# A change to a kernel

A Trainium2 kernel in Tile. Each change is traced through the code before it is run; then its result is given, and at the end why.

## The inputs

From the reference program:

~~~python
D_MODEL = 1024
BATCH = 1
SEQ = 512
DEPTH = 1
N_MIXERS = 2
D_FF = 4 * D_MODEL
EPS = 1e-6
GLA_HEADS = 4
GLA_DK = D_MODEL // 2
GLA_DV = D_MODEL
GLA_HEAD_K = GLA_DK // GLA_HEADS
GLA_HEAD_V = GLA_DV // GLA_HEADS
GLA_GATE_RANK = 16
GLA_GATE_NORM = 16.0
GLA_CHUNK = 64
GLA_IN = 2 * GLA_DK + 2 * GLA_DV + GLA_GATE_RANK
FOX_HEADS = 16
FOX_HEAD_DIM = D_MODEL // FOX_HEADS
FOX_BLOCK = 128
FOX_IN = 3 * D_MODEL + FOX_HEADS + D_MODEL
GDN_HEAD_K = 128
GDN_HEAD_V = 128
GDN_HEADS = D_MODEL // GDN_HEAD_V
GDN_CONV = 4
GDN_CHUNK = 64
GDN_QK_DIM = GDN_HEADS * GDN_HEAD_K
GDN_V_DIM = GDN_HEADS * GDN_HEAD_V
GDN_CONV_DIM = 2 * GDN_QK_DIM + GDN_V_DIM
ATT_HEAD_DIM = 128
ATT_HEADS = D_MODEL // ATT_HEAD_DIM
ATT_KV_HEADS = 2
ATT_Q_DIM = ATT_HEADS * ATT_HEAD_DIM
ATT_KV_DIM = ATT_KV_HEADS * ATT_HEAD_DIM
IDX_HEADS = 8
IDX_DIM = 64
TOPK_MAX = 256
Q_BLOCK = 128
ROPE_THETA = 500000.0
ROPE_FRACTION = 4
D_FF_2 = 4 * D_MODEL
_drawn_inputs = setup_inputs
def setup_inputs(seed=0):
    out = dict(first_inputs(seed))
    for name, value in second_inputs(seed + 1).items():
        if name != "x":
            out[name + "_2"] = value
    return out
def setup_inputs(seed=0):
    import zlib
    import numpy as np
    out = dict(_drawn_inputs(seed))
    spreads = {}
    factors = {'norm_mix_g_2': 3.689,
     'gdn_norm_g_2': 7.784,
     'q_norm_g_2': 8.0,
     'k_norm_g_2': 8.0,
     'norm_mlp_g_2': 11.252}
    for name, (base, spread) in spreads.items():
        noise = np.random.default_rng([zlib.crc32(name.encode()), seed]).standard_normal(out[name].shape)
        drawn = base * np.exp(spread * noise) if base else spread * noise
        out[name] = __import__('jax').numpy.asarray(drawn.astype(out[name].dtype))
    for name, factor in factors.items():
        out[name] = (out[name] * factor).astype(out[name].dtype)
    return out
~~~

## The kernel

This version passes the check below. Parts that the changes do not touch are left out, as marked.

~~~python
import numpy as np
from contextlib import ExitStack
import concourse.bass as bass
import concourse.tile as tile
from concourse import mybir
F32 = mybir.dt.float32
F32R = mybir.dt.float32r
BF16 = mybir.dt.bfloat16
U8 = mybir.dt.uint8
I32 = mybir.dt.int32
AF = mybir.ActivationFunctionType
OP = mybir.AluOpType
AX = mybir.AxisListType
PSUM = bass.MemoryType.PSUM
DRAM = bass.MemoryType.DRAM
S, D, F = 512, 1024, 4096
NT = S // 128
EPS = 1e-6
def wview(w, r0, nk, c0, nc_):
    return w[r0:r0 + nk * 128, c0:c0 + nc_].rearrange("(k p) c -> p k c", p=128)
class Ctx:
    def __init__(self, tc, stack, consts):
# ... lines 23 to 25 left out
        self.const = self.enter(tc.tile_pool(name="const", bufs=1))
        self.xp = self.enter(tc.tile_pool(name="xp", bufs=1))
        self.hp = self.enter(tc.tile_pool(name="hp", bufs=1))
        self.wp = self.enter(tc.tile_pool(name="wp", bufs=2))
        self.st = self.enter(tc.tile_pool(name="st", bufs=4))
        self.wk = self.enter(tc.tile_pool(name="wk", bufs=2))
        self.sm = self.enter(tc.tile_pool(name="sm", bufs=4))
        self.ps = self.enter(tc.tile_pool(name="ps", bufs=1, space=PSUM))
        self.dram = self.enter(tc.tile_pool(name="dr", bufs=1, space=DRAM))
        self.hT = (self.hp.tile([128, 8, S], F32R, name="hH"), self.hp.tile([128, 8, S], F32R, name="hL"))
        self.eps = {}
        for f in (1, 4):
            self.eps[f] = self.const.tile([128, 1], F32, name="eps%d" % f)
            nc.vector.memset(self.eps[f], f * EPS)
        nc.scalar.activation(self.const.tile([128, 1], F32, name="warm"), self.eps[1], AF.Sqrt)
        self.c, self.consts = {}, consts
    def load_consts(self, names):
        nc = self.nc
        for name in names:
            ap = self.consts[name]
            if name == "gmask":
                f = self.t2("gm")[:, 0:448]
                nc.gpsimd.dma_start(f, ap.rearrange("p l i -> p (l i)"))
                t = self.const.tile([128, 7, 64], U8, name="c_gmask")
                nc.gpsimd.tensor_copy(t.rearrange("p l i -> p (l i)"), f)
            else:
                t = self.const.tile(list(ap.shape), ap.dtype, name="c_" + name)
                nc.gpsimd.dma_start(t, ap)
            self.c[name] = t
    def psum(self, tag="pp", shape=(128, 512)):
        bufs = {"pp": 2, "pt": 2, "pa": 1, "pi": 1, "pr": 2}[tag]
        return self.ps.tile(list(shape), F32, name=tag, tag=tag, bufs=bufs)
    def gain(self, ap, n, eng=None):
        g = self.st.tile([128, n], F32, name="gain", tag="ws")
        (eng or self.nc.gpsimd).dma_start(g, bass.AP(tensor=ap.tensor, offset=ap.offset, ap=[[0, 128], [1, n]]))
        return g
    def split(self, H, L, src, eng=None):
        self.nc.scalar.activation(H, src, AF.Copy)
        if eng is None:
            self.nc.vector.tensor_sub(L, src, H.bitcast(F32))
        else:
            for k in range(src.shape[1]):
                eng.tensor_sub(L[:, k, :], src[:, k, :], H[:, k, :].bitcast(F32))
    def piece(self, w, r0, c0, n=512, eng=None):
        nc = self.nc
        H = self.wp.tile([128, 8, n], F32R, name="wH", tag="wH")
        L = self.wp.tile([128, 8, n], F32R, name="wL", tag="wL")
        for h in range(4):
            s = self.st.tile([128, 2, n], F32, name="ws", tag="ws")
            nc.sync.dma_start(s, wview(w, r0 + 256 * h, 2, c0, n))
            self.split(H[:, 2 * h:2 * h + 2, :], L[:, 2 * h:2 * h + 2, :], s, eng)
        return H, L
    def mm3(self, out, aH, aL, bH, bL, start, stop):
        m = self.nc.tensor.matmul
        m(out, aH, bH, start=start, stop=False)
        m(out, aL, bH, start=False, stop=False)
        m(out, aH, bL, start=False, stop=stop)
    def nat(self, a, W, t, ks=range(8)):
        (aH, aL), (H, L) = a, W
        p = self.psum("pp")
        for k in ks:
            ts = slice(t * 128, t * 128 + 128)
            self.mm3(p, aH[:, k, ts], aL[:, k, ts], H[:, k, :], L[:, k, :], k == ks[0], k == ks[-1])
        return p
    def nat_steps(self, a, W, t):
        (aH, aL), (H, L) = a, W
        p = self.psum("pp")
        ts = slice(t * 128, t * 128 + 128)
        for k in range(8):
            self.mm3(p, aH[:, k, ts], aL[:, k, ts], H[:, k, :], L[:, k, :], k == 0, k == 7)
            yield p
    def tr(self, a, W, m, p=None, ts=slice(0, S)):
        (aH, aL), (H, L) = a, W
        if p is None:
            p = self.psum("pp")
        for k in range(8):
            ms = slice(m * 128, m * 128 + 128)
            self.mm3(p[:, ts], H[:, k, ms], L[:, k, ms], aH[:, k, ts], aL[:, k, ts], k == 0, k == 7)
        return p
    def rstd(self, ss, n, w=1, f=1, ins=False):
        r = self.sm.tile([128, w], F32, name="rs", tag="rs%d" % w)
        i = self.nc.scalar.activation(r, ss, AF.Sqrt, scale=float(f) / n, bias=self.eps[f])
        self.nc.vector.reciprocal(r, r)
        return (r, i.ins) if ins else r
    def rsqrt(self, x, y, t):
        v = self.nc.vector
        v.tensor_scalar(t.bitcast(I32), x.bitcast(I32), 1, None, op0=OP.logical_shift_right)
        v.tensor_scalar(y.bitcast(I32), t.bitcast(I32), -1.0, 1597463007.0, op0=OP.mult, op1=OP.add)
        for _ in range(3):
            v.tensor_mul(t, y, y)
            v.scalar_tensor_tensor(t, t, -0.5, x, op0=OP.mult, op1=OP.mult)
            v.scalar_tensor_tensor(y, t, 1.5, y, op0=OP.add, op1=OP.mult)
    def sumsq(self, src, n, ss=None):
        if ss is None:
            ss = self.sm.tile([128, 1], F32, name="ss", tag="ss")
            j = self.wk.tile([128, 1024], BF16, name="junk", tag="t2", bufs=5)
        else:
            j = self.wk.tile([128, 256], BF16, name="junk2", bufs=1)
        self.nc.scalar.activation(j[:, :n], src, AF.Square, accum_out=ss)
        return ss
    def t2(self, name):
        return self.wk.tile([128, 512], F32, name=name, tag="t2", bufs=5)
    def xtile(self, t):
        return self.xp.tile([128, D], F32, name="x%d" % t, tag="x%d" % t)
    def to_T(self, src, t, b):
        nc, dst = self.nc, self.hT
        p = self.psum("pt")
        for j in range(4):
            nc.tensor.transpose(p[:, j * 128:j * 128 + 128], src[:, j * 128:j * 128 + 128], self.c["ident"])
        ks, ts = slice(4 * b, 4 * b + 4), slice(t * 128, t * 128 + 128)
        pv = p.rearrange("p (j t) -> p j t", j=4)
        self.split(dst[0][:, ks, ts], dst[1][:, ks, ts], pv)
    def norm_T(self, x, gain, t):
        r = self.rstd(self.sumsq(x, D), D)
        xn = []
        for j in (slice(0, 512), slice(512, 1024)):
            xn.append(self.t2("xn"))
            self.nc.vector.scalar_tensor_tensor(xn[-1], x[:, j], r, gain[:, j], op0=OP.mult, op1=OP.mult)
        for b in range(2):
            self.to_T(xn[b], t, b)
def gla(C, x_in, P, done):
    tc, nc = C.tc, C.nc
    hT = C.hT
# ... lines 149 to 151 left out
    with tc.tile_pool(name="gla", bufs=1) as G:
        w_in = P["l0_w_in"]
        def w2k(name, tag):
            return G.tile([128, 4, 128], F32, name=name, tag=tag, bufs={"X": 4, "c2": 14}[tag])
# ... lines 156 to 164 left out
        wup = G.tile([16, 512], F32, name="wup")
        nc.gpsimd.dma_start(wup, P["l0_w_gk_up"])
        bgk = C.const.tile([128, 4], F32, name="bgk")
        nc.gpsimd.dma_start(bgk, P["l0_b_gk"].rearrange("(h p) -> p h", p=128))
        gon = G.tile([128, 256], F32, name="gon")
        ap = P["l0_g_onorm"]
        nc.gpsimd.dma_start(gon, bass.AP(tensor=ap.tensor, offset=ap.offset, ap=[[0, 128], [1, 256]]))
        C.load_consts([n for n in C.consts if n != "ident"])
        gs = C.st.tile([128, 8, 128], F32, name="ws", tag="ws")
        nc.sync.dma_start(gs, wview(w_in, 0, 8, 2960, 128))
        gH = C.wp.tile([128, 8, 128], F32R, name="wH", tag="wH")
        gL = C.wp.tile([128, 8, 128], F32R, name="wL", tag="wL")
# ... lines 177 to 180 left out
        glow = G.tile([16, S], F32, name="glow")
# ... lines 182 to 210 left out
        rg = G.tile([128, NT, D], F32, name="rg")
        def gate(p, j, t):
            r = rg[:, t, j * 512:j * 512 + 512]
            nc.scalar.activation(r, p, AF.Tanh, scale=0.5)
            nc.vector.scalar_tensor_tensor(r, r, 1.0, p, op0=OP.add, op1=OP.mult)
            r2 = r.rearrange("p (h v) -> p h v", h=2)
            nc.gpsimd.tensor_mul(r2, r2, gon[:, None, :].to_broadcast([128, 2, 256]))
        def steps():
            for t in range(NT):
                for p in C.nat_steps(hT, Wv, t):
                    yield
                nc.scalar.activation(v[t][:, 512:1024], p, AF.Copy)
            for j in range(2):
                W = C.piece(w_in, 0, 2048 + 512 * j, eng=nc.gpsimd)
                for t in range(NT):
                    for p in C.nat_steps(hT, W, t):
                        yield
                    gate(p, j, t)
        fill = steps()
        filled = [0]
        def filler(n):
            for _ in range(n):
                filled[0] += 1
                next(fill, None)
        acc = [w2k("acc", "c2") for h in range(4)]
        qe, kn = [], []
        eb = G.tile([128, 4, 4], F32, name="eb")
        def halves(x, l):
            return x.rearrange("p c (n o s) -> p c n o s", o=2, s=1 << l)
        def exponents(h, l):
            s = 1 << l
            bl = halves(b[h], l)
            ref = bl[:, :, :, 0, s - 1:s].to_broadcast([128, 4, 64 // s, s])
            X = w2k("X", "X")
            Xl = halves(X, l)
            nc.vector.tensor_sub(Xl[:, :, :, 0, :], ref, bl[:, :, :, 0, :])
            nc.vector.tensor_sub(Xl[:, :, :, 1, :], bl[:, :, :, 1, :], ref)
            nc.scalar.activation(X, X, AF.Exp, scale=1.0 / 16.0)
            return X
        def factors(X, h, l):
            Xl = halves(X, l)
            for o, src in ((0, k), (1, q)):
                nc.vector.tensor_mul(Xl[:, :, :, o, :], Xl[:, :, :, o, :], halves(src[h], l)[:, :, :, o, :])
# ... lines 254 to 266 left out
        def place(p, h, l):
            n, s = 64 >> l, 1 << l
            if l > 4:
                for i in range(n):
                    ks = slice(2 * s * i, 2 * s * i + s)
                    nc.scalar.activation(halves(acc[h], l)[ks, :, i, 1, :],
                                         p.rearrange("p (c n s) -> p c n s", c=4, s=s)[ks, :, i, :], AF.Copy)
                return
            m = C.c["gmask"][:, l, :].rearrange("p (n s) -> p n s", s=s)
            nc.vector.copy_predicated(halves(acc[h], l)[:, :, :, 1, :],
                                      m[:, None].to_broadcast([128, 4, 64 // s, s]),
                                      p.rearrange("p (c n s) -> p c n s", c=4, s=s))
        def diagonal(h):
            p = C.psum("pa")
            for c in range(NT):
                nc.tensor.matmul(p[:, c * 128:c * 128 + 128], k[h][:, c, :], q[h][:, c, :], start=True, stop=True)
            nc.vector.tensor_mul(acc[h], p.rearrange("p (c i) -> p c i", c=4),
                                 C.c["ident"][:, None, :].to_broadcast([128, 4, 128]))
# ... lines 285 to 319 left out
        Wo = [C.piece(P["l0_w_out"], 0, 0), C.piece(P["l0_w_out"], 0, 512)]
        st = G.tile([128, 4, 256], F32, name="state")
        x1 = []
        def recur(c):
            ss = C.sm.tile([128, 4], F32, name="ss4", tag="ss4")
# ... lines 325 to 371 left out
def mlp(C, x, w1, w2, done):
    tc, nc = C.tc, C.nc
    hT = C.hT
    with tc.tile_pool(name="mlp", bufs=14) as M:
        def up(qn):
            u = []
            for j in range(2):
                W = C.piece(w1, 0, qn * 1024 + j * 512)
# ... lines 380 to 384 left out
                for m in range(4):
# ... lines 386 to 388 left out
                    H = M.tile([128, 512], F32R, name="uH")
                    L = M.tile([128, 512], F32R, name="uL")
# ... lines 391 to 396 left out
        def down(qn, u):
            for j in range(2):
                H, L = C.piece(w2, qn * 1024, j * 512)
                for t in range(NT):
                    p = C.psum("pp")
                    ts = slice(t * 128, t * 128 + 128)
                    for k in range(8):
                        C.mm3(p, u[k][0][:, ts], u[k][1][:, ts], H[:, k, :], L[:, k, :], k == 0, k == 7)
                    xs = x[t][:, j * 512:j * 512 + 512]
                    nc.vector.tensor_add(xs, p, xs)
                    if qn == 3:
                        done(t, j)
# ... lines 409 to 413 left out
FILL = -3.4028235e38
NEG = -3.0e38
class Hybrid:
    def __init__(self, C, P, H):
        self.C, self.P, self.H = C, P, H
# ... lines 419 to 421 left out
        def bc(name, ap, n, pool=H):
            t = pool.tile([128, n], F32, name=name)
            nc.gpsimd.dma_start(t, bass.AP(tensor=ap.tensor, offset=ap.offset, ap=[[0, 128], [1, n]]))
            return t
        self.bc = bc
        self.gg = bc("gg", P["gdn_norm_g_2"], 128)
        self.al = H.tile([128, 2], F32, name="al")
# ... lines 429 to 434 left out
        self.cw = H.tile([128, 4, 24], F32, name="cw")
        nc.vector.tensor_scalar(self.cw.rearrange("p j b -> p (j b)"), p[:, 0:96], 0.5, None, op0=OP.mult)
        self.m = [None] * NT
    def h512(self, t, w):
        return t.rearrange("p (h d) -> p h d", d=w)
    def small(self):
        C, nc, H = self.C, self.nc, self.H
        s1 = C.st.tile([128, 8, 128], F32, name="ws", tag="ws")
        nc.sync.dma_start(s1, wview(self.w, 0, 8, 6160, 128))
        s2 = C.st.tile([128, 8, 16], F32, name="ws", tag="ws")
        nc.sync.dma_start(s2, wview(self.w, 0, 8, 4096, 16))
        gH, gL = (self.A.tile([128, 8, 128], F32R, name="gw", tag="sm", bufs=2) for _ in range(2))
# ... lines 447 to 450 left out
        self.T = self.A.tile([128, S], F32, name="T")
# ... lines 452 to 455 left out
        self.sN = self.A.tile([128, NT, 128], F32, name="sN")
        nc.vector.tensor_copy(self.sN.rearrange("p t c -> p (t c)"), p)
        self.iw = H.tile([128, NT, 8], F32, name="iw")
        nc.vector.tensor_scalar(self.iw, self.sN[:, :, 104:112], 8.0 ** -0.5 * 64.0 ** -0.5, None, op0=OP.mult)
    def decays(self):
        C, nc, H = self.C, self.nc, self.H
        T = p = self.T
# ... lines 463 to 477 left out
        self.gcd = C.dram.tile([8, 512], F32, name="gcd")
        nc.gpsimd.dma_start(self.gcd[:, :], T[g8, :])
        gl = H.tile([128, 4], F32, name="gl")
        nc.vector.tensor_copy(gl[g8, :], T[g8, :].rearrange("p (c t) -> p c t", c=4)[:, :, 127])
        gld = C.dram.tile([1, 32], F32, name="gld")
        nc.gpsimd.dma_start(gld.rearrange("o (h c) -> (o h) c", h=8), gl[g8, :])
        glb = H.tile([128, 8, 4], F32, name="glb")
# ... lines 485 to 489 left out
        self.gc = H.tile([128, NT, 8], F32, name="gc")
        nc.vector.tensor_copy(self.gc, pv[:, :, 64:72])
        self.beta = H.tile([128, NT, 8], F32, name="beta")
        nc.vector.tensor_scalar(self.beta, pv[:, :, 96:104], 0.5, 0.5, op0=OP.mult, op1=OP.add)
        self.egc = H.tile([128, NT, 8], F32, name="egc")
        nc.scalar.activation(self.egc, self.gc, AF.Exp)
        nc.vector.tensor_scalar(self.egc, self.egc, -1.0, None, op0=OP.mult)
        self.edl = H.tile([128, NT, 8], F32, name="edl")
        nc.vector.tensor_sub(self.edl, glb.rearrange("p h c -> p c h"), self.gc)
        nc.scalar.activation(self.edl, self.edl, AF.Exp)
        self.egl = H.tile([128, 8, 4], F32, name="egl")
        nc.scalar.activation(self.egl, glb, AF.Exp)
    def rope(self, x, cos, sin, half, eng):
        nh = x.shape[1]
        a = self.A.tile([128, 8, 2, half], F32, name="ra%d" % half, tag="ra", bufs=1)[:, 0:nh]
        b = self.A.tile([128, 8, 2, half], F32, name="rb%d" % half, tag="rb", bufs=1)[:, 0:nh]
        x2 = x[:, :, 0:2 * half].rearrange("p h (o d) -> p h o d", o=2)
        eng.tensor_mul(a, x2, cos[:, None, None, :].to_broadcast([128, nh, 2, half]))
        for o in range(2):
            eng.tensor_mul(b[:, :, o, :], x2[:, :, 1 - o, :], sin[:, o:o + 1, :].to_broadcast([128, nh, half]))
        eng.tensor_add(x2, a, b)
    def rope_i(self, x, t):
        self.rope(x, self.C.c["cosi"][:, t, :], self.C.c["sini"][:, t, :, :], 8, self.nc.vector)
    def rope_a(self, x, t):
        self.rope(x, self.C.c["cosa"][:, t, :], self.C.c["sina"][:, t, :, :], 16, self.nc.vector)
    def index_q(self, W, t):
        C, nc = self.C, self.nc
        if t == 1:
            self.iqT = self.A.tile([128, 4, S], F32, name="iqT", tag="q8", bufs=2)
        x = self.A.tile([128, 512], F32, name="nq", bufs=2)
        nc.scalar.activation(x, C.nat(C.hT, W, t), AF.Copy)
        self.rope_i(self.h512(x, 64), t)
        p = C.psum("pt")
        for j in range(4):
            nc.tensor.transpose(p[:, j * 128:j * 128 + 128], x[:, j * 128:j * 128 + 128], C.c["ident"])
        nc.scalar.activation(self.iqT[:, :, t * 128:t * 128 + 128], p.rearrange("p (j t) -> p j t", j=4), AF.Copy)
    def index_k(self):
        C, nc = self.C, self.nc
        self.ikT = self.A.tile([128, S], F32, name="ikT")
        p = C.psum("pt")
        for t in range(NT):
            x = self.A.tile([128, 2, 64], F32, name="ik", bufs=2)
            nc.vector.tensor_copy(x[:, 0, :], self.sN[:, t, 0:64])
            self.rope_i(x[:, 0:1, :], t)
            nc.vector.tensor_copy(x[:, 1, :], x[:, 0, :])
            nc.tensor.transpose(p[:, t * 128:t * 128 + 128], x.rearrange("p a d -> p (a d)"), C.c["ident"])
        nc.scalar.activation(self.ikT, p, AF.Copy)
    def score(self, t):
        C, nc = self.C, self.nc
        n = t * 128 + 128
        w = self.A.tile([128, S], F32, name="score", bufs=3)[:, 0:n]
        for h in range(8):
# ... lines 542 to 545 left out
            r = self.A.tile([128, S], F32, name="ir", bufs=2)[:, 0:n]
# ... lines 547 to 554 left out
    def select(self, t, w):
        C, nc = self.C, self.nc
        n = t * 128 + 128
        for _ in range(16):
            m8 = C.sm.tile([128, 8], F32, name="m8", tag="m8")
            nc.vector.max(m8, w)
            nc.vector.match_replace(w, m8, w, FILL)
            yield
        mb = self.A.tile([128, S], BF16, name="mb", tag="mb%d" % t)[:, 0:n]
        nc.vector.tensor_scalar(mb, w, FILL, -1.0e30, op0=OP.not_equal, op1=OP.mult)
        self.mb[t] = mb
    def headnorm(self, p, nh, gain, t, out, c0):
        C, nc = self.C, self.nc
        n = nh * 128
        pv = self.h512(p[:, 0:n], 128)
        x = self.A.tile([128, 512], F32, name="nq", bufs=2)
        xv = self.h512(x[:, 0:n], 128)
        ss = C.sm.tile([128, 4], F32, name="ss4", tag="ss4")
# ... lines 573 to 583 left out
    def att_kv(self, W, t):
        C, nc = self.C, self.nc
        if t == 0:
            self.KT = self.A.tile([128, 2, S], F32, name="KT")
            self.V = self.A.tile([128, NT, 256], F32, name="V")
        p = C.nat(C.hT, W, t)
        nc.scalar.activation(self.V[:, t, :], p[:, 256:512], AF.Copy)
        self.headnorm(p, 2, self.kg, t, self.KT, 0)
    def att_q(self, W, kv, t):
        C = self.C
        if t == 0:
            self.QT[kv] = self.A.tile([128, 4, S], F32, name="QT", tag="q8", bufs=2)
        self.headnorm(C.nat(C.hT, W, t), 4, self.qg, t, self.QT[kv], 0)
    def attend(self, t, kv):
        C, nc = self.C, self.nc
        n = t * 128 + 128
        sc = 128.0 ** -0.5
        sums = C.sm.tile([128, 4], F32, name="sums", tag="sums")
        po = C.psum("pi")
        for j in range(4):
            p = C.psum("pr")
            nc.tensor.matmul(p[:, 0:n], self.QT[kv][:, j, t * 128:t * 128 + 128], self.KT[:, kv, 0:n], start=True, stop=True)
            se = self.A.tile([128, 2, S], F32, name="sm", tag="sm", bufs=2)
            s, e = se[:, 0, 0:n], se[:, 1, 0:n]
            mx = C.sm.tile([128, 1], F32, name="mx", tag="mx")
# ... lines 609 to 617 left out
        r = C.sm.tile([128, 4], F32, name="rsum", tag="rsum")
# ... lines 619 to 625 left out
    def gate_first(self, W, t):
        C = self.C
        self.m[t] = C.xtile(t)
        self.nc.scalar.activation(self.m[t][:, 0:512], C.nat(C.hT, W, t), AF.Copy, scale=0.5)
    def gate_second(self, W, t):
        C, nc = self.C, self.nc
        g = self.A.tile([128, 512], F32, name="nq", bufs=2)
        nc.scalar.activation(g, C.nat(C.hT, W, t), AF.Tanh, scale=0.5)
        ms = self.m[t][:, 512:1024]
        nc.vector.scalar_tensor_tensor(ms, g, 1.0, ms, op0=OP.add, op1=OP.mult)
    def conv(self, p, blk, out):
        nc = self.nc
        w = self.cw
        u = self.C.t2("u")
        nc.scalar.activation(u, p, AF.Copy)
        nc.scalar.activation(out, p, AF.Copy, scale=w[:, 3, blk:blk + 1])
        for d in (1, 2, 3):
            nc.vector.scalar_tensor_tensor(out[:, d:], u[:, 0:S - d], w[:, 3 - d, blk:blk + 1], out[:, d:],
                                           op0=OP.mult, op1=OP.add)
        nc.scalar.activation(u, out, AF.Tanh)
        nc.vector.scalar_tensor_tensor(out, u, 1.0, out, op0=OP.add, op1=OP.mult)
    def to_nat(self, xT, tag="pt"):
        p = self.C.psum(tag)
        for c in range(NT):
            cs = slice(c * 128, c * 128 + 128)
            self.nc.tensor.transpose(p[:, cs], xT[:, cs], self.C.c["ident"])
        return p
    def sq4(self, p, ss):
        for c in range(NT):
            self.C.sumsq(p[:, c * 128:c * 128 + 128], 128, ss[:, c:c + 1])
    def g2(self, name, bufs):
        return self.B.tile([128, S], F32, name=name, tag=name, bufs=bufs)
    def bcol(self, c):
        return c[:, :, None].to_broadcast([128, NT, 128])
    def gdn_decay(self, h):
        C, nc = self.C, self.nc
        gcb = C.t2("gcb")
        nc.sync.dma_start(gcb, self.gcd[h:h + 1, :].to_broadcast([128, S]))
        Dm = self.g2("qk", 4)
        for t in range(NT):
            cs = slice(t * 128, t * 128 + 128)
            nc.vector.scalar_tensor_tensor(Dm[:, cs], gcb[:, cs], self.gc[:, t, h:h + 1], C.c["dmask"],
                                           op0=OP.subtract, op1=OP.min)
        nc.scalar.activation(Dm, Dm, AF.Exp)
        qd = self.g2("qd", 4)
        nc.scalar.activation(qd, gcb, AF.Exp)
        return dict(qk=Dm, qd=qd, h=h)
    def gdn_k(self, p, hd):
        C, nc = self.C, self.nc
        h = hd["h"]
        kT = hd["kT"] = self.g2("kT", 4)
        self.conv(p, 8 + h, kT)
        pA = C.psum("pa")
        for t in range(NT):
            cs = slice(t * 128, t * 128 + 128)
            nc.tensor.matmul(pA[:, cs], kT[:, cs], kT[:, cs], start=True, stop=True)
        pn = self.to_nat(kT)
        c = hd["c"] = self.B.tile([128, 2, 4], F32, name="cc", bufs=5)
        self.sq4(pn, c[:, 0])
        nc.vector.tensor_scalar(c[:, 0], c[:, 0], EPS, None, op0=OP.add)
        nc.vector.reciprocal(c[:, 1], c[:, 0])
        nc.vector.tensor_mul(c[:, 1], c[:, 1], self.beta[:, :, h])
        AT = hd["AT"] = self.AT[h // 2 % 2][:, 512 * (h % 2):512 * (h % 2) + 512]
        for t in range(NT):
            cs = slice(t * 128, t * 128 + 128)
            nc.vector.scalar_tensor_tensor(AT[:, cs], pA[:, cs], c[:, 1, t:t + 1], hd["qk"][:, cs],
                                           op0=OP.mult, op1=OP.mult)
        kd = hd["kd"] = self.g2("kd", 4)
        for t in range(NT):
            cs = slice(t * 128, t * 128 + 128)
            nc.scalar.activation(kd[:, cs], pn[:, cs], AF.Copy, scale=self.edl[:, t, h:h + 1])
    def gdn_q(self, p, hd):
        C, nc = self.C, self.nc
        qT = C.t2("qT")
        self.conv(p, hd["h"], qT)
        pQ = C.psum("pa")
        for t in range(NT):
            cs = slice(t * 128, t * 128 + 128)
            nc.tensor.matmul(pQ[:, cs], hd["kT"][:, cs], qT[:, cs], start=True, stop=True)
        nc.vector.tensor_mul(hd["qk"], pQ, hd["qk"])
        nc.gpsimd.tensor_mul(hd["qd"], qT, hd["qd"])
        self.sq4(self.to_nat(qT), self.ssq[:, hd["h"]])
    def gdn_v(self, p, hd):
        C, nc = self.C, self.nc
        vT = C.t2("vT")
        self.conv(p, 16 + hd["h"], vT)
        y = C.sm.tile([128, 4], F32, name="ny", tag="ny")
        x = hd["c"][:, 0]
        C.rsqrt(x, y, C.sm.tile([128, 4], F32, name="nt", tag="nt"))
        nc.vector.tensor_mul(y, y, x)
        bv = hd["bv"] = self.g2("bv", 4)
        nc.vector.tensor_mul(self.h512(bv, 128), self.h512(self.to_nat(vT), 128), self.bcol(y))
    def substitute(self, pair):
        C, nc, B = self.C, self.nc, self.B
        eng = nc.vector
        da = C.dram.tile([32, 32, 32], F32, name="da", tag="da", bufs=2)
        AT = self.AT[pair[0]["h"] // 2 % 2].rearrange("p (c t) -> p c t", c=8)
        for b in range(4):
            bs = slice(32 * b, 32 * b + 32)
            nc.sync.dma_start(da[8 * b:8 * b + 8].rearrange("c j i -> j c i"), AT[bs, :, bs])
        blk = self.blk[pair[0]["h"] // 2 % len(self.blk)]
        nc.sync.dma_start(blk.rearrange("p j i -> p (j i)"),
                          da.rearrange("b j i -> b (j i)")[None].to_broadcast([4, 32, 1024]))
        T, tmp, Uo = self.T3
        eng.tensor_copy(T, C.c["eye8"])
        for j in range(31):
            n = 31 - j
            eng.tensor_mul(tmp[:, 0:n], blk[:, j, j + 1:, None].to_broadcast([128, n, 8]),
                           T[:, j:j + 1, :].to_broadcast([128, n, 8]))
            eng.tensor_sub(T[:, j + 1:], T[:, j + 1:], tmp[:, 0:n])
        eng.tensor_copy(Uo, T.rearrange("p i c -> p c i"))
        du = C.dram.tile([32, 4, 8, 32], F32, name="du", tag="du", bufs=2)
        nc.sync.dma_start(du.rearrange("b o k i -> o b (k i)"), Uo.rearrange("p k i -> p (k i)"))
        U = self.U[pair[0]["h"] // 2 % len(self.U)]
        for b in range(4):
            bs = slice(32 * b, 32 * b + 32)
            nc.sync.dma_start(U[bs, :, bs], du[8 * b:8 * b + 8].rearrange("c o k i -> (o k) c i"))
        for i, hd in enumerate(pair):
            hd["U"] = U[:, 4 * i:4 * i + 4, :]
    def invert(self, hd):
        C, nc, B = self.C, self.nc, self.B
        AT = self.h512(hd["AT"], 128)
        U = hd["U"]
        pi = ("pi", "pa")[hd["h"] % 2]
        p = C.psum(pi)
        for c in range(4):
            nc.tensor.transpose(p[:, c * 128:c * 128 + 128], U[:, c, :], C.c["ident"])
        Tm = B.tile([128, S], F32, name="Tm", bufs=2)
# ... lines 754 to 756 left out
        a = [slice(32 * b, 32 * b + 32) for b in range(4)]
        p = C.psum(pi)
        pv = p[:, 0:128].rearrange("p (c k) -> p c k", c=4)
        for c in range(4):
            m(pv[a[1], c], AT[a[0], c, a[1]], Tm[a[0], c, a[0]], start=True, stop=True)
            m(pv[a[3], c], AT[a[2], c, a[3]], Tm[a[2], c, a[2]], start=True, stop=True)
        Q = self.Q[hd["h"] % 2]
# ... lines 764 to 779 left out
        Q = self.Q[hd["h"] % 2]
# ... lines 781 to 786 left out
    def recur(self, hd, c):
        C, nc, B = self.C, self.nc, self.B
        h = hd["h"]
        if c == 0:
            hd["st"] = B.tile([128, 128], F32, name="st", bufs=3)
            hd["o"] = self.g2("o", 2)
        st = hd["st"]
        cs = slice(c * 128, c * 128 + 128)
        p = C.psum("pr")
        if c:
            nc.tensor.matmul(p[:, 0:128], hd["kT"][:, cs], st, start=True, stop=True)
            y = B.tile([128, 128], F32, name="y", bufs=2)
            nc.vector.scalar_tensor_tensor(y, p[:, 0:128], self.egc[:, c, h:h + 1], hd["bv"][:, cs],
                                           op0=OP.mult, op1=OP.add)
        else:
            y = hd["bv"][:, cs]
        nc.tensor.matmul(p[:, 128:256], hd["U"][:, c, :], y, start=True, stop=True)
        v2 = B.tile([128, 128], F32, name="v2", bufs=2)
        nc.scalar.activation(v2, p[:, 128:256], AF.Copy, scale=hd["c"][:, 1, c:c + 1])
        if c < NT - 1:
            nc.tensor.matmul(p[:, 384:512], hd["kd"][:, cs], v2, start=True, stop=True)
        po = p[:, 256:384]
        nc.tensor.matmul(po, hd["qk"][:, cs], v2, start=True, stop=(c == 0))
        if c:
            nc.tensor.matmul(po, hd["qd"][:, cs], st, start=False, stop=True)
        if c == 0:
            nc.vector.tensor_copy(st, p[:, 384:512])
# ... lines 814 to 816 left out
        C.sumsq(po, 128, self.sso[:, h, c:c + 1])
        nc.vector.tensor_copy(hd["o"][:, cs], po)
    def zgate(self, W, j, t):
        C, nc = self.C, self.nc
        js = slice(512 * j, 512 * j + 512)
        p = C.nat(C.hT, W, t)
        Z = C.t2("Z")
        nc.scalar.activation(Z, p, AF.Tanh, scale=0.5)
        nc.vector.scalar_tensor_tensor(Z, Z, 1.0, p, op0=OP.add, op1=OP.mult)
        zv = self.h512(Z, 128)
        nc.gpsimd.tensor_mul(zv, zv, self.gg[:, None, :].to_broadcast([128, 4, 128]))
        nc.sync.dma_start(self.zd[t][:, js], Z)
    def agate(self, W, j, t):
        C, nc = self.C, self.nc
        js = slice(512 * j, 512 * j + 512)
        Z = C.t2("Zl")
        nc.sync.dma_start(Z, self.zd[t][:, js])
        g = C.t2("ga")
        nc.scalar.activation(g, C.nat(C.hT, W, t), AF.Tanh, scale=0.5)
        nc.vector.scalar_tensor_tensor(Z, g, 1.0, Z, op0=OP.add, op1=OP.mult)
        return Z
    def outnorm(self, j):
        C, nc = self.C, self.nc
        hs = slice(4 * j, 4 * j + 4)
        f = self.B.tile([128, 3, 4, NT], F32, name="f", bufs=2)
        x, y = f[:, 0], f[:, 1]
        nc.vector.tensor_scalar(x, self.ssq[:, hs], EPS, 128.0 * 128.0 * EPS, op0=OP.add, op1=OP.mult)
        nc.vector.tensor_add(x, x, self.sso[:, hs])
        nc.vector.tensor_scalar(x, x, 16.0 / 128.0, None, op0=OP.mult)
        C.rsqrt(x, y, f[:, 2])
        return y
    def merge(self, j, t, y, Z, last):
        C, nc = self.C, self.nc
        js = slice(512 * j, 512 * j + 512)
        a = C.t2("am")
        nc.sync.dma_start(a, self.ad[t][:, js])
        o = C.t2("om")
        n = 512 - 128 * len(last)
        nc.sync.dma_start(o[:, 0:n], self.od[t][:, 512 * j:512 * j + n])
        for h in range(4):
            hs = slice(h * 128, h * 128 + 128)
            src = o[:, hs] if h * 128 < n else last[h - n // 128]["o"][:, t * 128:t * 128 + 128]
            nc.vector.scalar_tensor_tensor(o[:, hs], src, y[:, h, t:t + 1], Z[:, hs], op0=OP.mult, op1=OP.mult)
        nc.vector.tensor_add(o, o, a)
        C.to_T(o, t, j)
    def piece2(self, c0, c1):
        C, nc = self.C, self.nc
        H = C.wp.tile([128, 8, 512], F32R, name="wH", tag="wH")
        L = C.wp.tile([128, 8, 512], F32R, name="wL", tag="wL")
        for j, c in ((0, c0), (1, c1)):
            for h in range(2):
                s = C.st.tile([128, 4, 256], F32, name="ws", tag="ws")
                nc.sync.dma_start(s, wview(self.w, 512 * h, 4, c, 256))
                d = (slice(None), slice(4 * h, 4 * h + 4), slice(256 * j, 256 * j + 256))
                C.split(H[d], L[d], s, nc.gpsimd)
        return H, L
    def gdn(self):
        C, nc, hT, w = self.C, self.nc, self.C.hT, self.w
        x = [C.xtile(t) for t in range(NT)]
        self.AT = x[1:3]
        self.blk = [x[3].rearrange("p (j i) -> p j i", j=32)]
        self.T3 = [x[0][:, 256 * i:256 * i + 256].rearrange("p (a b) -> p a b", b=b) for i, b in enumerate((8, 8, 32))]
        self.Q = [x[0][:, 768:1024].rearrange("p (a b) -> p a b", b=64), self.B.tile([128, 4, 64], F32, name="Q")]
        self.od = C.dram.tile([NT, 128, D], F32, name="od")
        self.ssq = self.H.tile([128, 8, 4], F32, name="ssq")
        self.sso = self.H.tile([128, 8, 4], F32, name="sso")
        self.zd = C.dram.tile([NT, 128, D], F32, name="zd")
        self.U = [self.B.tile([128, 2 * NT, 128], F32, name="U%d" % i) for i in range(2)]
# ... lines 885 to 889 left out
        def proj(s):
            i = order.index(s)
            if i % 2 == 0:
                Wq[i // 2] = self.piece2(*[cols[n[0]] + 256 * int(n[1]) for n in order[i:i + 2]])
            return (C.tr(hT, Wq[i // 2], 2 * (i % 2) + j) for j in range(2))
        hd = {}
        def pair(g):
            return hd[2 * g], hd[2 * g + 1]
        def R(g):
            for x in pair(g):
                self.invert(x)
            for c in range(NT):
                for x in pair(g):
                    self.recur(x, c)
            if g < 3:
                for x in pair(g):
                    h = x["h"]
                    nc.sync.dma_start(self.od[:, :, h * 128:h * 128 + 128].rearrange("c p d -> p c d"),
                                      self.h512(x["o"], 128))
        def K(g):
            for h in (2 * g, 2 * g + 1):
                hd[h] = self.gdn_decay(h)
            for p, x in zip(proj("k%d" % g), pair(g)):
                self.gdn_k(p, x)
            self.substitute(pair(g))
        def Q(g):
            for p, x in zip(proj("q%d" % g), pair(g)):
                self.gdn_q(p, x)
        def V(g):
            for p, x in zip(proj("v%d" % g), pair(g)):
                self.gdn_v(p, x)
        def gates(c):
            return C.piece(w, 0, c, eng=nc.gpsimd)
        def Z(j, *ts):
            for t in ts:
                self.zgate(Wz[j], j, t)
        def G(*ts):
            for t in ts:
                nc.sync.dma_start(self.zd[t][:, 0:512], self.agate(W, 0, t))
        Wz = {}
        K(0)
        Wz[0] = gates(3072)
        Z(0, 0, 1)
        K(1)
        Z(0, 2, 3)
        Q(0)
        V(0)
        R(0)
        K(2)
        Wz[1] = gates(3584)
        Z(1, 0, 1)
        Q(1)
        Z(1, 2, 3)
        V(1)
        R(1)
        K(3)
        Q(2)
        W = gates(6232)
        G(0, 1)
        V(2)
        R(2)
        G(2, 3)
        Q(3)
        V(3)
        with self.tc.high_priority():
            R(3)
        W = gates(6744)
        Wo = [C.piece(self.P["w_out_2"][0], 0, 512 * j) for j in range(2)]
        y = [self.outnorm(j) for j in range(2)]
        out = []
        for t in range(NT):
            out.append(C.xtile(t))
            nc.gpsimd.dma_start(out[t], self.xd[t])
            self.merge(1, t, y[1], self.agate(W, 1, t), pair(3))
            z = C.t2("Zm")
            nc.sync.dma_start(z, self.zd[t][:, 0:512])
            self.merge(0, t, y[0], z, [])
        for j in range(2):
            for t in range(NT):
                xs = out[t][:, j * 512:j * 512 + 512]
                nc.vector.tensor_add(xs, C.nat(hT, Wo[j], t), xs)
                if j:
                    self.done(out[t], t)
        return out
    def run(self):
        C, nc, tc = self.C, self.nc, self.tc
        w, hT = self.w, C.hT
        with tc.tile_pool(name="att", bufs=1) as self.A:
            self.qg = self.bc("qg", self.P["q_norm_g_2"], 128, self.A)
            self.kg = self.bc("kg", self.P["k_norm_g_2"], 128, self.A)
            self.QT, self.mb = [None, None], [C.c["cmask"], None, None, None]
            W = C.piece(w, 0, 5648)
            Wk = C.piece(w, 0, 5136)
            for f, X, t in ((self.index_q, W, 1), (self.index_q, W, 2), (self.att_kv, Wk, 0), (self.att_kv, Wk, 1),
                            (self.index_q, W, 3), (self.att_kv, Wk, 2)):
                f(X, t)
            self.small()
            self.att_kv(Wk, 3)
            self.index_k()
            def columns(c):
                return C.piece(w, 0, c, eng=nc.gpsimd)
            sc = [None] + [self.score(t) for t in range(1, NT)]
            def rounds():
                for t in range(1, NT):
                    yield from self.select(t, sc[t])
            sel = rounds()
            def select(n):
                for _ in range(n):
                    next(sel, None)
            select(4)
            Wq, Wg = columns(4112), columns(7256)
            for q, t in ((1, 0), (1, 1), (0, 0), (1, 2), (0, 1), (1, 3), (0, 2), (0, 3)):
                if q:
                    self.att_q(Wq, 0, t)
                else:
                    self.gate_first(Wg, t)
                select(4)
            Wq, Wg = columns(4624), columns(7768)
            for t in range(NT):
                self.att_q(Wq, 1, t)
                select(4)
            with tc.issue_after(self.sqrt):
                for t in range(NT):
                    nc.scalar.activation(self.m[t][:, 0:512], self.m[t][:, 0:512], AF.Tanh)
                for kv in range(2):
                    for t in range(NT):
                        self.attend(t, kv)
                    if not kv:
                        self.decays()
                for t in range(NT):
                    self.gate_second(Wg, t)
            self.ad = C.dram.tile([NT, 128, D], F32, name="ad")
            for t in range(NT):
                nc.sync.dma_start(self.ad[t], self.m[t])
        with tc.tile_pool(name="gdn", bufs=1) as self.B:
            return self.gdn()
        return self.o
def hybrid(C, x, P, done):
    with C.tc.tile_pool(name="hy", bufs=1) as H:
        return hybrid_in(C, x, P, H, done)
def hybrid_in(C, x, P, H, done):
    nc = C.nc
    xd = C.dram.tile([NT, 128, D], F32, name="xd")
    for t in range(NT):
        nc.gpsimd.dma_start(xd[t], x[t])
    hy = Hybrid(C, P, H)
    hy.xd, hy.done = xd, done
    return hy.run()
def rope_consts(rot):
    half = rot // 2
    inv = (500000.0 ** (-np.arange(0, rot, 2, dtype=np.float32) / np.float32(rot)).astype(np.float64)).astype(np.float32)
    ang = np.arange(S, dtype=np.float32)[:, None] * inv[None, :]
    c, s = np.cos(ang), np.sin(ang)
    c = c.reshape(NT, 128, half).transpose(1, 0, 2)
    s = np.stack([-s, s], 1).reshape(NT, 128, 2, half).transpose(1, 0, 2, 3)
    return np.ascontiguousarray(c), np.ascontiguousarray(s)
def gla_masks():
    j = np.arange(128)[:, None]
    out = np.zeros((128, 7, 64), np.float32)
    for l in range(7):
        s = 1 << l
        n, r = np.divmod(np.arange(64), s)
        out[:, l, :] = (j // (2 * s) == n[None, :]) & (j % (2 * s) < s)
    return out
# ... lines 1054 to 1066 left out
def kernel_body(tc, out, consts, P):
    nc = tc.nc
    with ExitStack() as stack:
        C = Ctx(tc, stack, consts)
        def norm_for(gain):
            g = []
            def done(x, t):
                if not g:
                    g.append(C.gain(P[gain], D))
                C.norm_T(x, g[0], t)
            return done
        x = gla(C, P["x"], P, norm_for("l0_norm_ffn"))
        fin, mix = [], []
        def after_first(t, j):
            if j == 0:
                return
            if not fin:
                fin.append(C.gain(P["final_norm"], D))
                mix.append(C.gain(P["norm_mix_g_2"], D))
            xt = x[t]
            r = C.rstd(C.sumsq(xt, D), D)
            nc.vector.scalar_tensor_tensor(xt, xt, r, fin[0], op0=OP.mult, op1=OP.mult)
            C.norm_T(xt, mix[0], t)
# ... lines 1090 to 1092 left out
        def store(t, j):
            js = slice(j * 512, j * 512 + 512)
            nc.sync.dma_start(ov[:, t, js], x[t][:, js])
        mlp(C, x, P["w_mlp_up_2"][0], P["w_mlp_down_2"][0], store)
_INS = ["x", "l0_norm_mix", "l0_w_in", "l0_w_gk_up", "l0_b_gk", "l0_g_onorm", "l0_w_out", "l0_norm_ffn",
        "l0_w_ff1", "l0_w_ff2", "final_norm", "norm_mix_g_2", "w_in_2", "conv_w_2", "a_log_2", "dt_bias_2",
        "gdn_norm_g_2", "q_norm_g_2", "k_norm_g_2", "w_out_2", "norm_mlp_g_2", "w_mlp_up_2", "w_mlp_down_2"]
def kernel(**inputs):
# ... lines 1101 to 1104 left out
    def dram(name, a):
        arrays[name] = a = np.ascontiguousarray(a)
        return nc.dram_tensor(name, a.shape, mybir.dt.from_np(a.dtype), kind="ExternalInput").ap()
    P = {n: dram(f"in_{n}_dram", inputs[n]) for n in _INS}
    consts = {n: dram(f"const_{n}", a) for n, a in host_consts().items()}
    out = nc.dram_tensor("out_0_dram", (1, S, D), F32, kind="ExternalOutput").ap()
# ... lines 1111 to 1115 left out
~~~

## The check

Each version is built for the chip and then run in the instruction-level simulator with its race detector on. The run must end, and the outputs must be finite and agree with the reference within bounds. A version can fail by a data race, a semaphore race, a deadlock, NaN or inf, wrong values, a read of memory that it has not written, or a refusal by the build. The simulator fills memory that was never written with NaN and refuses most reads of bytes that still belong to an earlier tile. Tile gives a tile its slot at its first write; tiles of one tag take their slots in the order in which the code first writes them, while other ready work may be reordered; a deadlock over slots is found when the kernel is built. The race detector takes semaphore waits and drains, with what follows from them, as order. Queue order serves between TensorE's matmuls and transposes, except in the row-tile case below; on another engine it does not order a compute instruction's write after an earlier compute instruction's read, whatever the distance. It also counts as data races, when nothing orders them, two engines on one PSUM bank and 32-partition quadrant, reads included; two matmuls from different row tiles of one tiling mode into one bank and quadrant; and two Pool instructions in which different Q7 cores both read or both write the same 16 partitions, the cores being counted from each operand's start partition. A wait on an engine's compute instruction covers its earlier compute instructions. Most reads of SBUF or PSUM bytes last written under another tensor's name are refused, padding included.

## Change 1, to the kernel above

~~~diff
--- before.py
+++ after.py
@@ -80,12 +80,13 @@
         m(out, aH, bH, start=start, stop=False)
         m(out, aL, bH, start=False, stop=False)
         m(out, aH, bL, start=False, stop=stop)
-    def nat(self, a, W, t, ks=range(8)):
+    def nat(self, a, W, t, ks=range(8), p=None):
         (aH, aL), (H, L) = a, W
-        p = self.psum("pp")
+        if p is None:
+            p = self.psum("pp")
         for k in ks:
             ts = slice(t * 128, t * 128 + 128)
-            self.mm3(p, aH[:, k, ts], aL[:, k, ts], H[:, k, :], L[:, k, :], k == ks[0], k == ks[-1])
+            self.mm3(p, aH[:, k, ts], aL[:, k, ts], H[:, k, :], L[:, k, :], k == 0, k == 7)
         return p
     def nat_steps(self, a, W, t):
         (aH, aL), (H, L) = a, W
@@ -688,8 +689,9 @@
         AT = hd["AT"] = self.AT[h // 2 % 2][:, 512 * (h % 2):512 * (h % 2) + 512]
         for t in range(NT):
             cs = slice(t * 128, t * 128 + 128)
-            nc.vector.scalar_tensor_tensor(AT[:, cs], pA[:, cs], c[:, 1, t:t + 1], hd["qk"][:, cs],
-                                           op0=OP.mult, op1=OP.mult)
+            i = nc.vector.scalar_tensor_tensor(AT[:, cs], pA[:, cs], c[:, 1, t:t + 1], hd["qk"][:, cs],
+                                               op0=OP.mult, op1=OP.mult)
+        hd["AT_ins"] = i.ins
         kd = hd["kd"] = self.g2("kd", 4)
         for t in range(NT):
             cs = slice(t * 128, t * 128 + 128)
@@ -702,7 +704,7 @@
         for t in range(NT):
             cs = slice(t * 128, t * 128 + 128)
             nc.tensor.matmul(pQ[:, cs], hd["kT"][:, cs], qT[:, cs], start=True, stop=True)
-        nc.vector.tensor_mul(hd["qk"], pQ, hd["qk"])
+        hd["qk_ins"] = nc.vector.tensor_mul(hd["qk"], pQ, hd["qk"]).ins
         nc.gpsimd.tensor_mul(hd["qd"], qT, hd["qd"])
         self.sq4(self.to_nat(qT), self.ssq[:, hd["h"]])
     def gdn_v(self, p, hd):
@@ -715,17 +717,19 @@
         nc.vector.tensor_mul(y, y, x)
         bv = hd["bv"] = self.g2("bv", 4)
         nc.vector.tensor_mul(self.h512(bv, 128), self.h512(self.to_nat(vT), 128), self.bcol(y))
-    def substitute(self, pair):
-        C, nc, B = self.C, self.nc, self.B
-        eng = nc.vector
-        da = C.dram.tile([32, 32, 32], F32, name="da", tag="da", bufs=2)
+    def blocks_out(self, pair):
+        C, nc = self.C, self.nc
+        da = pair[0]["da"] = C.dram.tile([32, 32, 32], F32, name="da", tag="da", bufs=2)
         AT = self.AT[pair[0]["h"] // 2 % 2].rearrange("p (c t) -> p c t", c=8)
         for b in range(4):
             bs = slice(32 * b, 32 * b + 32)
             nc.sync.dma_start(da[8 * b:8 * b + 8].rearrange("c j i -> j c i"), AT[bs, :, bs])
-        blk = self.blk[pair[0]["h"] // 2 % len(self.blk)]
-        nc.sync.dma_start(blk.rearrange("p j i -> p (j i)"),
-                          da.rearrange("b j i -> b (j i)")[None].to_broadcast([4, 32, 1024]))
+    def blocks_in(self, pair):
+        self.nc.sync.dma_start(self.blk.rearrange("p j i -> p (j i)"),
+                               pair[0]["da"].rearrange("b j i -> b (j i)")[None].to_broadcast([4, 32, 1024]))
+    def substitute(self, pair):
+        C, nc, blk = self.C, self.nc, self.blk
+        eng = nc.vector
         T, tmp, Uo = self.T3
         eng.tensor_copy(T, C.c["eye8"])
         for j in range(31):
@@ -826,10 +830,11 @@
         zv = self.h512(Z, 128)
         nc.gpsimd.tensor_mul(zv, zv, self.gg[:, None, :].to_broadcast([128, 4, 128]))
         nc.sync.dma_start(self.zd[t][:, js], Z)
-    def agate(self, W, j, t):
+    def agate(self, W, j, t, Z=None):
         C, nc = self.C, self.nc
         js = slice(512 * j, 512 * j + 512)
-        Z = C.t2("Zl")
+        if Z is None:
+            Z = C.t2("Zl")
         nc.sync.dma_start(Z, self.zd[t][:, js])
         g = C.t2("ga")
         nc.scalar.activation(g, C.nat(C.hT, W, t), AF.Tanh, scale=0.5)
@@ -845,7 +850,7 @@
         nc.vector.tensor_scalar(x, x, 16.0 / 128.0, None, op0=OP.mult)
         C.rsqrt(x, y, f[:, 2])
         return y
-    def merge(self, j, t, y, Z, last):
+    def merge(self, j, t, y, Z, last=()):
         C, nc = self.C, self.nc
         js = slice(512 * j, 512 * j + 512)
         a = C.t2("am")
@@ -858,7 +863,7 @@
             src = o[:, hs] if h * 128 < n else last[h - n // 128]["o"][:, t * 128:t * 128 + 128]
             nc.vector.scalar_tensor_tensor(o[:, hs], src, y[:, h, t:t + 1], Z[:, hs], op0=OP.mult, op1=OP.mult)
         nc.vector.tensor_add(o, o, a)
-        C.to_T(o, t, j)
+        return o
     def piece2(self, c0, c1):
         C, nc = self.C, self.nc
         H = C.wp.tile([128, 8, 512], F32R, name="wH", tag="wH")
@@ -874,7 +879,7 @@
         C, nc, hT, w = self.C, self.nc, self.C.hT, self.w
         x = [C.xtile(t) for t in range(NT)]
         self.AT = x[1:3]
-        self.blk = [x[3].rearrange("p (j i) -> p j i", j=32)]
+        self.blk = x[3].rearrange("p (j i) -> p j i", j=32)
         self.T3 = [x[0][:, 256 * i:256 * i + 256].rearrange("p (a b) -> p a b", b=b) for i, b in enumerate((8, 8, 32))]
         self.Q = [x[0][:, 768:1024].rearrange("p (a b) -> p a b", b=64), self.B.tile([128, 4, 64], F32, name="Q")]
         self.od = C.dram.tile([NT, 128, D], F32, name="od")
@@ -911,7 +916,10 @@
                 hd[h] = self.gdn_decay(h)
             for p, x in zip(proj("k%d" % g), pair(g)):
                 self.gdn_k(p, x)
-            self.substitute(pair(g))
+            self.blocks_out(pair(g))
+        def solve(g, after):
+            with self.tc.issue_after(after):
+                self.substitute(pair(g))
         def Q(g):
             for p, x in zip(proj("q%d" % g), pair(g)):
                 self.gdn_q(p, x)
@@ -925,51 +933,69 @@
                 self.zgate(Wz[j], j, t)
         def G(*ts):
             for t in ts:
-                nc.sync.dma_start(self.zd[t][:, 0:512], self.agate(W, 0, t))
+                nc.sync.dma_start(self.zd[t][:, 0:512], self.merge(0, t, y0, self.agate(W, 0, t)))
         Wz = {}
         K(0)
+        self.blocks_in(pair(0))
         Wz[0] = gates(3072)
         Z(0, 0, 1)
         K(1)
+        solve(0, hd[3]["AT_ins"])
         Z(0, 2, 3)
         Q(0)
+        self.blocks_in(pair(1))
         V(0)
         R(0)
         K(2)
+        solve(1, hd[4]["AT_ins"])
         Wz[1] = gates(3584)
         Z(1, 0, 1)
         Q(1)
         Z(1, 2, 3)
+        self.blocks_in(pair(2))
         V(1)
         R(1)
+        y0 = self.outnorm(0)
         K(3)
+        solve(2, hd[7]["AT_ins"])
         Q(2)
         W = gates(6232)
-        G(0, 1)
+        G(0)
         V(2)
+        self.blocks_in(pair(3))
+        G(1)
         R(2)
-        G(2, 3)
         Q(3)
+        solve(3, hd[6]["qk_ins"])
         V(3)
         with self.tc.high_priority():
             R(3)
+        G(2, 3)
         W = gates(6744)
-        Wo = [C.piece(self.P["w_out_2"][0], 0, 512 * j) for j in range(2)]
-        y = [self.outnorm(j) for j in range(2)]
+        Wo = C.piece(self.P["w_out_2"][0], 0, 0)
+        Zs = []
+        for t in range(NT):
+            Zs.append(self.agate(W, 1, t, self.g2(("kd", "bv")[t % 2], 4)))
+            om = C.t2("om")
+            nc.sync.dma_start(om, self.zd[t][:, 0:512])
+            C.to_T(om, t, 0)
+        y1 = self.outnorm(1)
+        ps = [C.psum(n) for n in ("pp", "pp", "pa", "pi")]
+        for t in range(NT):
+            C.nat(hT, Wo, t, range(4), ps[t])
         out = []
         for t in range(NT):
             out.append(C.xtile(t))
             nc.gpsimd.dma_start(out[t], self.xd[t])
-            self.merge(1, t, y[1], self.agate(W, 1, t), pair(3))
-            z = C.t2("Zm")
-            nc.sync.dma_start(z, self.zd[t][:, 0:512])
-            self.merge(0, t, y[0], z, [])
-        for j in range(2):
-            for t in range(NT):
-                xs = out[t][:, j * 512:j * 512 + 512]
-                nc.vector.tensor_add(xs, C.nat(hT, Wo[j], t), xs)
-                if j:
-                    self.done(out[t], t)
+            C.to_T(self.merge(1, t, y1, Zs[t], pair(3)), t, 1)
+        for t in range(NT):
+            C.nat(hT, Wo, t, range(4, 8), ps[t])
+            nc.vector.tensor_add(out[t][:, 0:512], ps[t], out[t][:, 0:512])
+        Wo = C.piece(self.P["w_out_2"][0], 0, 512)
+        for t in range(NT):
+            xs = out[t][:, 512:1024]
+            nc.vector.tensor_add(xs, C.nat(hT, Wo, t), xs)
+            self.done(out[t], t)
         return out
     def run(self):
         C, nc, tc = self.C, self.nc, self.tc
~~~

### Trace

1. The hunks, in order.
- `nat`: gains `p=None`; start and stop flags become `k == 0` and `k == 7`.
- `gdn_k`: keeps the last AT instruction as `AT_ins`. `gdn_q`: keeps `qk_ins`.
- `substitute`: split into `blocks_out` (AT to DRAM `da`, `bufs=2`), `blocks_in` (`da` to `self.blk` in x3) and the vector solve.
- `agate`: optional Z tile. `merge`: returns `o` and no longer calls `to_T`.
- `self.blk`: a view instead of a list of one.
- Schedule: `solve(g, after)` under `issue_after`. `G` merges half 0 and stores it in `zd`. `y0` is computed early.
- Tail: Z tiles go to tags `kd`/`bv`, and four PSUM tiles (pp, pp, pa, pi) hold split accumulations. `Wo` is loaded one half at a time.

2. Flags in `nat`. The printed callers either use `range(8)`, where the flags equal the old ones, or the new pair `range(4)` and `range(4, 8)`. For the pair, k=0 has start=True. k=3 ends with stop=False, k=4 starts with start=False, and k=7 stops. The Trainium skill's PSUM page says a matmul without the first flag adds where the bit is set, and a first flag clears only its own bank and quadrants. Are other groups opened in these banks in between? The merges between them call `to_T`, which uses `pt`. The four accumulators each hold a bank of their own, so the partial sums stay. An unseen caller with other `ks` is not assessed.

3. PSUM slots. Banks: pp 2 + pt 2 + pa 1 + pi 1 + pr 2 = 8, as before. `ps` takes both pp, pa and pi at their first matmuls. All `agate` calls, which use pp, come earlier in the code. `invert` in R(3), which uses pi/pa, also comes earlier. The next pp request is the second-half `nat`, after all four `tensor_add(..., ps[t], ...)`. Nothing in between wants a slot held by a later reader, so no slot cycle.

4. `blk`, a single buffer. Sequence: in(0), solve(0), in(1), solve(1), in(2), solve(2), in(3), solve(3). In the code: in(0) after K(0); solve(0) after K(1); in(1) after Q(0); solve(1) after K(2); in(2) before V(1); solve(2) after K(3); in(3) after V(2); solve(3) after Q(3). Each solve reads its own pair's data, and each overwrite is traced after the previous reader, so the tracked WAR dependency holds it.

5. `da`, in DRAM with `bufs=2`. At K(2), in(0), the reader of `da`(0), is long past. At K(3), in(1), the reader of `da`(1), is past too: it was traced before V(0). Closed.

6. AT and U, alternating by g % 2. K(2) writes AT[0], last read by `invert` in R(0), before K(2). K(3) writes AT[1] after R(1). solve(2) writes U[0] after R(0), and solve(3) writes U[1] after R(1). Does each R(g) follow solve(g)? R(0) after solve(0), R(1) after solve(1), R(2) after solve(2), R(3) after solve(3): yes. T, tmp and Uo occupy x0 columns 0 to 767 and Q[0] columns 768 to 1023, disjoint.

7. `issue_after`. The anchors are hd[3], hd[4], hd[7] `AT_ins` and hd[6] `qk_ins`; all are vector instructions traced before their solves (K(1), K(2), K(3), Q(3)). Could an anchor depend on its solve? Every data and queue edge here runs from later code to earlier code, so without a slot wait on later code there is no cycle. `i` in `gdn_k` is bound by the four-trip loop. The edge gives queue order only; data order comes from the tracked dependencies.

8. `y0 = self.outnorm(0)` after R(1). It reads `ssq[:, 0:4]`, written by Q(0) and Q(1), and `sso[:, 0:4]`, written in R(0) and R(1). The `f` tag has 2 slots and two tiles in all, y0 and y1. All written, no slot wait.

9. `G(t)`. `agate` reads `zd[t][:, 0:512]`, written by `Z(0, ...)`. `merge` with `last=()` gives n = 512 and reads `od[t][:, 0:512]`, heads 0 to 3, stored in R(0) and R(1) since g < 3. `ad` was written before the pool change. Then `o` overwrites the same `zd` columns, a WAR on a tracked DRAM tile. t2 live at most: Zl, ga, am, om = 4 of 5.

10. W and the wp slots (2). G(2,3) runs after R(3) and before `W = gates(6744)`, so the closure still names 6232. Could Q(3)'s `piece2` starve? Assuming the pairing in the left-out `order` follows the unchanged K/Q/V sequence, its pair takes the slot freed by V(2), while 6232 holds the other. gates(6744) then takes the slot freed by V(3), the first `Wo` the one freed by G(3), and the second `Wo` the one freed by `agate(W, 1, 3)`. No wait on later code.

11. hT, a single copy. Trip t of the tail: `agate` reads all k at columns of t, then `to_T(om, t, 0)` overwrites k 0..3 of those columns. t=0 writes columns 0..127 and t=1 reads 128..255; t=3 likewise touches only 384..511. Does a later reader still need the old k 0..3? The only later readers are the Wo products, which want the new data. `to_T(..., t, 1)` writes k 4..7, whose old readers in the tail were all `agate`. Finally `self.done(out[t], t)` overwrites columns of t after the `nat` calls for that t. The halves match rows 0..511 and 512..1023 of `Wo`.

12. Z tiles. `g2("kd", 4)` for t=0 and 2, `g2("bv", 4)` for t=1 and 3. The ninth and tenth tiles of each tag reuse slots of hd[4] and hd[5], dead after R(2). Each is [128, 512] F32, filled whole by DMA before `scalar_tensor_tensor` reads it. Closed by `nc.sync.dma_start(Z, self.zd[t][:, js])`.

13. `merge(1, ...)`: n = 256, `od` columns 512..767 come from R(2), and heads 6 and 7 from the two live `o` tiles. `out[t]` reuses the x tags after R(3)'s last reads of AT and Q. Both halves of `out[t]` are summed before `done`. x0 to x3 are rewritten in full by DMA from `xd`.

14. Operands. No new instruction kind, no GpSimd or DMA touch of PSUM, no new dtype. SBUF gains no tag or slot. The left-out lines of `gdn` set up `order`, `cols` and perhaps U; whether they index `self.blk` is not visible.

15. Weighing. No fault is found on the printed lines. The riskiest new access is the in-place overwrite of hT k 0..3 inside the gate loop, with the accumulators held across the merges. It is closed by the read of columns t in `agate` before `C.to_T(om, t, 0)`, and by `k == 0, k == 7` with separate banks. The forecast is a pass.

Verdict before the run: it passes the check (chance of passing: 89 in 100).

### Result

The version passed the check.

## Why change 1 passed

A near version deadlocked:

~~~text
DeadlockException: Deadlock detected!
Tile om_9991 (needed by I-9992, InstDMACopy from kernel.py::859) is waiting for a slot of tag 't2' of pool 'wk' (bufs=5); all of that tag's slots are held by Zl_9764, Zl_9803, Zl_9842, Zl_9881, am_9989.
Tile wH_10336 (needed by I-10340, InstActivation from kernel.py::63) is waiting for a slot of tag 'wH' (without tag= or offset=, a tile's tag is its name) of pool 'wp' (bufs=2); all of that tag's slots are held by wH_10111, wH_9746.
[cut]
~~~

From that version to this one:

~~~diff
--- before.py
+++ after.py
@@ -831,8 +831,9 @@
         nc.gpsimd.tensor_mul(zv, zv, self.gg[:, None, :].to_broadcast([128, 4, 128]))
         nc.sync.dma_start(self.zd[t][:, js], Z)
-    def agate(self, W, j, t):
+    def agate(self, W, j, t, Z=None):
         C, nc = self.C, self.nc
         js = slice(512 * j, 512 * j + 512)
-        Z = C.t2("Zl")
+        if Z is None:
+            Z = C.t2("Zl")
         nc.sync.dma_start(Z, self.zd[t][:, js])
         g = C.t2("ga")
@@ -975,5 +976,5 @@
         Zs = []
         for t in range(NT):
-            Zs.append(self.agate(W, 1, t))
+            Zs.append(self.agate(W, 1, t, self.g2(("kd", "bv")[t % 2], 4)))
             om = C.t2("om")
             nc.sync.dma_start(om, self.zd[t][:, 0:512])
~~~

The place most easily broken is the tail's first loop. It keeps four gate tiles in `Zs` until the later loop that calls `self.merge(1, t, y1, Zs[t], pair(3))`. In the near version each came from `Z = C.t2("Zl")`, and tag `t2` has 5 slots. The message lists the holders: `Zl_9764, Zl_9803, Zl_9842, Zl_9881, am_9989`. The first merge needs `am` and `om` together, which makes 6 tiles. No `Zl` can be released first, because its last reader is the merge of its own trip, and the first of these waits for `om_9991`. The blocked `wH_10336` is likely a consequence.

Here `self.g2(("kd", "bv")[t % 2], 4)` puts two tiles in `kd` and two in `bv`. Each tag has 4 slots and already served eight heads. The two extra tiles need two slots, and those of heads 4 and 5 have their last readers in R(2), so no release depends on a later merge. `t2` then carries `ga` and `om` in a gate trip and `am` and `om` in a merge trip. The shapes agree at [128, 512] F32, and `nc.sync.dma_start(Z, self.zd[t][:, js])` fills the tile before it is read.

The deciding rule, that a tile waits for a free slot of its tag, comes from the message and the check's description.

On a chip. No chip run of this version is shown, and a pass in the simulator leaves that open.

The trace in hindsight. The forecast was right. Step 12 decided it: two `kd` and two `bv` tiles reuse slots of heads 4 and 5, free after R(2). One clause is false: step 2 says that the merges call `to_T`, but here `merge` only returns `o`, and the tail's loop calls `C.to_T` on it; the PSUM argument is unchanged, since that call still uses `pt`. Step 9's `t2` count, Zl, ga, am, om, is right for one trip of `G`, but nowhere is the tail's `t2` use counted with four gate tiles alive, and step 15 names the hT overwrite as riskiest instead. The pass settles under the check the weight slots of step 10, which rested on the left-out `order`, and the left-out use of `self.blk` raised in step 14.

To carry over. When a loop collects tiles in a list for a later loop, count all of them against the tag's slots together with the tiles that the later loop needs before it releases the first. If they move to another tag, check that the slots they take there have their last readers earlier.
